# A change to a kernel

A Trainium2 kernel in raw Bass. Each change is traced through the code before it is run; then its result is given, and at the end why.

## The inputs

From the reference program:

~~~python
D_MODEL = 1024
BATCH = 1
SEQ = 512
DEPTH = 1
DEC_BATCH = 1
DEC_SEQ = 64
PAST_LEN = 128
CHUNK = 64
Q_BLOCK = 128
ROPE_THETA = 500000.0
EPS = 1e-6
H_A = 8
Q_LORA = 384
KV_LORA = 256
QK_NOPE = 64
QK_ROPE = 32
V_A = 128
MLA_SCALE = 1.0 / math.sqrt(QK_NOPE + QK_ROPE)
H_B = 8
D_B = 64
V_B = 2 * D_B
ROT_B = D_B // 4
DIFF_SCALE = 1.0 / math.sqrt(D_B)
N_GROUPS = 4
EXP_PER_GROUP = 8
N_EXPERTS = N_GROUPS * EXP_PER_GROUP
TOP_K_IN_GROUP = 2
D_EXPERT = 256
D_PLE = 256
IN_SIZES = (Q_LORA, KV_LORA, QK_ROPE, H_B * 2 * D_B, H_B * 2 * D_B, H_B * V_B, D_MODEL, D_MODEL)
IN_COLS = sum(IN_SIZES)
IN_OFFSETS = tuple(sum(IN_SIZES[:i + 1]) for i in range(len(IN_SIZES) - 1))
kernel_name = 'hybrid_mla_diffattn_hmoe_stream_step'
~~~

The reference program's inputs, by name, type and shape:

~~~text
x_prompt: float32 [1, 512, 1024]
x_sample: float32 [1, 64, 1024]
p_prompt: float32 [1, 1, 512, 256]
p_sample: float32 [1, 1, 64, 256]
cache_mla_ckv: float32 [1, 1, 128, 256]
cache_mla_krope: float32 [1, 1, 128, 32]
cache_diff_k: float32 [1, 1, 128, 8, 2, 64]
cache_diff_v: float32 [1, 1, 128, 8, 128]
g_mix: float32 [1, 1024]
w_in: float32 [1, 1024, 5792]
g_q_lat: float32 [1, 384]
w_uq: float32 [1, 384, 768]
g_kv_lat: float32 [1, 256]
w_uk: float32 [1, 256, 512]
w_uv: float32 [1, 256, 1024]
g_mla_qn: float32 [1, 64]
g_mla_qr: float32 [1, 32]
g_mla_kn: float32 [1, 64]
g_mla_kr: float32 [1, 32]
g_diff_q: float32 [1, 64]
g_diff_k: float32 [1, 64]
lambda_q1: float32 [1, 64]
lambda_k1: float32 [1, 64]
lambda_q2: float32 [1, 64]
lambda_k2: float32 [1, 64]
g_diff_sub: float32 [1, 128]
w_out: float32 [1, 1024, 1024]
g_ffn: float32 [1, 1024]
w_router_grp: float32 [1, 1024, 4]
b_router_grp: float32 [1, 4]
w_router_exp: float32 [1, 1024, 32]
b_router_exp: float32 [1, 32]
w_exp_in: float32 [1, 32, 1024, 512]
w_exp_out: float32 [1, 32, 256, 1024]
g_ple: float32 [1, 1024]
w_ple_gate: float32 [1, 1024, 1024]
w_ple_proj: float32 [1, 256, 1024]
~~~

## The kernel

This version passes the check below. Parts that the changes do not touch are left out, as marked.

~~~python
import math
from contextlib import ExitStack
import numpy as np
import concourse.bass as bass
from concourse import mybir
F32 = mybir.dt.float32
F32R = mybir.dt.float32r
I32 = mybir.dt.int32
U32 = mybir.dt.uint32
ACT = mybir.ActivationFunctionType
ALU = mybir.AluOpType
AX = mybir.AxisListType
P = 128
D = 1024
SEQ, DEC, PAST = 512, 64, 128
CHUNK = 64
PT = SEQ // P
TILES = PT + 1
ROWS = [P] * PT + [DEC]
# ... lines 20 to 24 left out
H = 8
QL, KVL, NOPE, RD = 384, 256, 64, 32
HD = NOPE + RD
MLA_SCALE = 1.0 / math.sqrt(HD)
DB = 64
VB = 128
# ... lines 31 to 33 left out
NG, EPG = 4, 8
NE = NG * EPG
DE = 256
DP = 256
NBLK = NE + (2 * (SEQ + DEC) - NE) // P
REAL = SEQ + DEC
# ... lines 40 to 43 left out
    def __init__(self, name, kind, src, col, width, kt, tiles, lhs, split, half=0):
        self.name, self.kind, self.src, self.col, self.width = name, kind, src, col, width
        self.kt, self.tiles, self.lhs, self.split, self.half = kt, tiles, lhs, split, half
def plan():
    columns, at = {}, 0
# ... lines 49 to 61 left out
    latent = [Item("uk", "norm", "w_uk", 0, 512, 2, TILES + 1, "ckv", False), uv[0], uq[0], uv[1], uq[1]]
# ... lines 63 to 66 left out
def number(keys):
    return {k: i for i, k in enumerate(keys)}
def trunk(nc, a, o):
    first, latent, outp, ple = plan()
    phases = [first, latent, outp, ple]
    items = [c for ph in phases for c in ph]
    start = {id(ph): sum(len(x) for x in phases[:i]) for i, ph in enumerate(phases)}
    units = number([(i, t) for i, c in enumerate(items) for t in range(c.tiles)])
# ... lines 75 to 81 left out
    EG, ERING = 12, 6
# ... lines 83 to 86 left out
    tgroups = [("x", t, s) for t in range(TILES) for s in range(2)]
# ... lines 88 to 97 left out
    tg = number(tgroups)
    with ExitStack() as ctx:
        def sb(name, shape, dt=F32, c=ctx):
            return c.enter_context(nc.sbuf_tensor(name, shape, dt))
        def sem(name):
            return ctx.enter_context(nc.semaphore(name))
        def dram(name, shape, dt=F32):
            return nc.dram_tensor(name, shape, dt, kind="Internal").ap()
        acc = ctx.enter_context(nc.psum_tensor("acc", [P, 6, 512], F32))
        tp = ctx.enter_context(nc.psum_tensor("tp", [P, 2, 512], F32))
        va_rows = dram("va_rows", [TOK + P, D])
        hn_rows = dram("hn_rows", [REAL, D])
# ... lines 110 to 115 left out
        grow = sb("grow", [P, D])
# ... lines 117 to 119 left out
        zs = sb("zs", [P, 6, 512])
        sq = sb("sq", [P, 512])
# ... lines 122 to 154 left out
        expert_of = sb("expert_of", [1, NBLK + 2], I32)
        n_blocks = sb("n_blocks", [1, 2], I32)
        row_in = sb("row_in", [P, 2, 1], I32)
        row_out = sb("row_out", [P, 2, 1], I32)
# ... lines 159 to 165 stand in the diff
        iota = sb("iota", [P, 320], c=route)
# ... lines 167 to 173 stand in the diff
        elo = sb("elo", [P, ERING, D], F32R, c=moe)
        xg = sb("xg", [P, 2, D], c=moe)
        xhi = sb("xhi", [P, 2, 8, P], F32R, c=moe)
# ... lines 177 to 183 left out
        ptok = sb("ptok", [P, TILES, DP], c=tail)
        phi = sb("phi", [P, 2, TOK], F32R, c=tail)
        plo = sb("plo", [P, 2, TOK], F32R, c=tail)
# ... lines 187 to 193 stand in the diff
        ss_z = [part(0, 48), part(48, 48)]
        r_z = [part(96, 48), part(144, 48)]
        ss_x, r_x = part(192, 5), part(200, 5)
# ... lines 197 to 205 left out
        zeroed = sem("zeroed")
        hi_done, lo_done, w_used = sem("hi_done"), sem("lo_done"), sem("w_used")
        z_done, z_copied = sem("z_done"), sem("z_copied")
        sq_done, ss_done, rstd_done, y_done = sem("sq_done"), sem("ss_done"), sem("rstd_done"), sem("y_done")
        t_done, t_copied, hi_copied, pt_copied = sem("t_done"), sem("t_copied"), sem("hi_copied"), sem("pt_copied")
# ... lines 211 to 219 left out
        comb_done = {p: sem(f"comb_done_{p}") for p in "ba"}
        sqo_done, ro_done = sem("sqo_done"), sem("ro_done")
        merged_done = sem("merged_done")
# ... lines 223 to 233 stand in the diff
            if tg[key] >= 2:
                wait_group_copied(eng, tgroups[tg[key] - 2])
        def dmas_of(i):
# ... lines 237 to 246 left out
        def kas(t):
            flat = [pr, prT, qz][max(t - 3, 0)][:, :, :, :].rearrange("p a b c -> p (a b c)")
            at = t * H * HD if t < 4 else 0
            return flat[:, at:at + H * HD]
        def wait_slot_free(eng, i, t):
            before = [n for n in range(i) if uses_zs(n) and items[n].tiles > t]
# ... lines 253 to 279 left out
        def y_norm_of_phase(ph):
            return sum(c.tiles for x in phases[:phases.index(ph) + 1] for c in x if c.kind == "norm")
        hi_index = number([k for k in tgroups if k[0] in ("x", "merged", "pe", "hp")])
        y_index = number([(i, t) for i, c in enumerate(items) if c.kind in ("norm", "residual", "ple")
# ... lines 284 to 298 left out
        def wait_ring_free(eng, n):
# ... lines 300 to 302 left out
            if (i, g) in inner_granules:
                eng.wait_ge(w_used, inner_granules[(i, g)] + 1)
            else:
                eng.wait_ge(z_done, units[(i, items[i].tiles - 1)] + 1)
# ... lines 307 to 315 stand in the diff
            sem("logits_done"), sem("grp_shift"), sem("grp_exp"), sem("exp2_in"), sem("exp2_out"))
        hot_done, rank_done, plan_in, plan_done, routed = (
            sem("hot_done"), sem("rank_done"), sem("plan_in"), sem("plan_done"), sem("routed"))
        ld_e = [sem(f"ld_e{j}") for j in range(EG)]
        ld_xg = [sem(f"ld_xg{j}") for j in range(2)]
        hi_e, lo_e, used_e, t_e, thi_e, tlo_e = (sem("hi_e"), sem("lo_e"), sem("used_e"), sem("t_e"), sem("thi_e"),
                                                 sem("tlo_e"))
# ... lines 323 to 332 left out
        ORDER = [(0, g) for g in range(4)] + [(1, g) for g in range(4)] + [(0, 4), (0, 5), (1, 4), (1, 5)]
        residual_last = start[id(outp)] + 1
        ple_first = start[id(ple)]
        def late_sync(sp):
            for dst, src in ((w_r[:, :, 0:NG], a["w_rg"].rearrange("(k p) n -> p k n", p=P)),
# ... lines 338 to 342 left out
                             (before[:, :], a["c_before"])):
                sp.dma_start(dst, src).then_inc(ld_late, 16)
# ... lines 345 to 367 stand in the diff
                        sp.wait_ge(lo_e, i * EG + (q + 1))
                    load_pair(i * 2 + 2, range(ERING), halved)
                    with sp.If(i * 2 + 2 < n):
# ... lines 371 to 377 stand in the diff
                sp.dma_start(ysum[0:ROWS[t], t % 2, :, :],
                             y_rows.rearrange("(j n) d -> n j d", j=2)[t * P:t * P + ROWS[t], :, :]
                             ).then_inc(ld_y[t % 2], 16)
                sp.dma_start(ptok[0:ROWS[t], t, :], a["p"][t * P:t * P + ROWS[t], :]).then_inc(ld_p, 16)
            for i, g in every[RAW:]:
                load_granule(sp, i, g)
        def late_tensor(pe, turn, run):
# ... lines 385 to 395 stand in the diff
                mm.then_inc(logits_done, 1)
            pe.wait_ge(hot_done, 1)
            pe.wait_ge(ones_set, 1)
            for t in range(TILES):
                for u in range(t + 1):
                    pe.matmul(acc[:, t, 0:NE], (before if u == t else ones)[:, :], R["hot"][:, u, :],
                              start=(u == 0), stop=(u == t))
            for u in range(TILES):
                mm = pe.matmul(acc[:, 5, 0:NE], ones[:, :], R["hot"][:, u, :], start=(u == 0), stop=(u == TILES - 1))
            mm.then_inc(rank_done, 1)
            pe.wait_ge(plan_in, 1)
            for n in range(2 * TILES):
                mm = pe.matmul(acc[:, 0, 0:3 * NBLK], R["in_block"][:, n, :], R["what"][:, n, :], start=(n == 0),
                               stop=(n == 2 * TILES - 1))
            mm.then_inc(plan_done, 1)
# ... lines 411 to 424 left out
            with pe.Fori(0, PAIRS) as i:
                with pe.If(i * 2 < n):
                    def bank_free(g):
                        pe.wait_ge(tlo_e, i * 6 + (g + 3))
                    def product(q, out, lhs, n0, n1, first_, last_):
                        for x, w in ((0, 0), (0, 1), (1, 0)):
                            mm = pe.matmul(out, lhs[x], (ehi, elo)[w][:, q % ERING, n0:n1],
                                           start=(first_ and x + w == 0), stop=(last_ and x == 1))
                        return mm
                    def hidden(b):
                        pe.wait_ge(tlo_e, i * 6 + (1, 3)[b])
                        for g in range(4):
                            q = 4 * b + g
                            pe.wait_ge(lo_e, i * EG + (q + 1))
                            for k in range(2):
                                kk = 2 * g + k
                                mm = product(q, acc[:, b, :], (xhi[:, b, kk, :], xlo[:, b, kk, :]), 512 * k,
# ... lines 442 to 455 left out
                    def outputs(b, group):
# ... lines 457 to 459 left out
                        for k in range(2):
                            q = 8 + 2 * b + k
                            pe.wait_ge(lo_e, i * EG + (q + 1))
                            for half in range(2):
                                mm = product(q, acc[:, 2 + 2 * b + half, :], (ghi[:, b, k, :], glo[:, b, k, :]),
# ... lines 465 to 505 left out
        def squares_of_h(act, after, done, dst):
            for t in range(TILES):
                after(t)
                if t:
                    act.wait_ge(done, t)
# ... lines 511 to 523 stand in the diff
            def halve_tokens(b, s, bank):
                act.activation(xhi[:, b, 4 * s:4 * s + 4, :], tp[:, bank, :].rearrange("p (k r) -> p k r", r=P),
                               ACT.Copy).then_inc(thi_e, 1)
            for q in range(2):
                act.wait_ge(ld_e[q], 16)
# ... lines 529 to 532 left out
            for q in range(2, ERING):
                act.wait_ge(ld_e[q], 16)
                halve_weights(q)
            with act.Fori(0, PAIRS) as i:
                with act.If(i * 2 < n):
                    def split(q, next_=0):
                        act.wait_ge(ld_e[q], i * 16 + 16 * (1 + next_))
# ... lines 540 to 547 left out
                    def turned_g(b, group):
                        act.wait_ge(t_e, i * 6 + (group + 5))
                        act.activation(ghi[:, b, :, :], tp[:, group % 2, 0:DE].rearrange("p (k r) -> p k r", r=P),
                                       ACT.Copy).then_inc(thi_e, 1)
                    def result(b):
                        act.wait_ge(used_e, i * EG + (2 * b + 10))
# ... lines 554 to 558 left out
            squares_of_h(act, lambda t: act.wait_ge(y_added, t + 1), f_sq, ss_f)
            for t in range(TILES):
                halve_hi("pe", 0, t, 2, phi)
            for t in range(TILES):
                for s in range(2):
                    halve_hi("hp", s, t, 4, lhi2)
            run(ple)
        R, at = {}, 0
        for name, shape in (("lg", (TILES, 8)), ("m8", (TILES, 8)), ("le", (TILES, NE)), ("v8", (TILES, 8)),
# ... lines 568 to 574 stand in the diff
            names = "abc"[:len(shape)]
            if len(shape) > 1:
                v = v.rearrange(f"p ({' '.join(names)}) -> p {' '.join(names)}", **dict(zip(names, shape)))
            R[name] = v
            at += n
        R["i8"] = rt[:, at:at + 8 * TILES].bitcast(U32).rearrange("p (a b) -> p a b", b=8)
# ... lines 581 to 589 stand in the diff
        R["oh_blk"] = rt[:, at:at + 10 * NBLK].rearrange("p (a b) -> p a b", b=NBLK)
# ... lines 591 to 623 stand in the diff
            link(dve.tensor_tensor(R["le"], lgt[:, :, NG:NG + NE],
                                   b_r[:, NG:NG + NE].unsqueeze(1).broadcast_to([P, TILES, NE]), ALU.add))
            link(dve.tensor_tensor(R["lg"][:, :, 0:NG], lgt[:, :, 0:NG],
                                   b_r[:, 0:NG].unsqueeze(1).broadcast_to([P, TILES, NG]), ALU.add))
            for t in range(TILES):
                ins = dve.max(R["m8"][:, t, :], R["lg"][:, t, :])
            link(ins)
            dve.tensor_tensor(R["shifted"], R["lg"][:, :, 0:NG], R["m8"][:, :, 0:1].broadcast_to([P, TILES, NG]),
                              ALU.subtract).then_inc(grp_shift, 1)
# ... lines 633 to 645 left out
            dve.tensor_tensor(R["d2"], R["v8"][:, :, 1], R["v8"][:, :, 0], ALU.subtract).then_inc(exp2_in, 1)
# ... lines 647 to 650 left out
                ins = dve.tensor_copy(R["idx"][:, j, :], R["i8"][:, :, j])
            link(ins)
            for j in range(2):
                ins = dve.tensor_tensor(R["hot1"][:, j, :, :],
                                        R["idx"][:, j, :].unsqueeze(2).broadcast_to([P, TILES, NE]),
                                        io_e.unsqueeze(1).broadcast_to([P, TILES, NE]), ALU.is_equal)
            link(ins)
            for j in range(2):
                ins = dve.tensor_tensor(R["hot1"][:, j, :, :], R["hot1"][:, j, :, :],
                                        token[:, :, 1:2].broadcast_to([P, TILES, NE]), ALU.mult)
            link(ins)
            dve.tensor_tensor(R["hot"], R["hot1"][:, 0, :, :], R["hot1"][:, 1, :, :], ALU.add).then_inc(hot_done, 1)
            dve.wait_ge(grp_exp, 1)
            link(dve.tensor_reduce(R["gsum"], R["e_grp"], AX.X, ALU.add))
            link(dve.reciprocal(R["gsum"], R["gsum"]))
            dve.wait_ge(exp2_out, 1)
            link(dve.tensor_scalar(R["d2"], R["e2"], 1.0, None, ALU.add))
            link(dve.reciprocal(R["d2"], R["d2"]))
# ... lines 669 to 682 stand in the diff
            for j in range(2):
                ins = dve.tensor_reduce(R["slot"][:, j * TILES:j * TILES + TILES], R["hot1"][:, j, :, :], AX.X,
                                        ALU.add)
            link(ins)
            for j in range(2):
                ins = dve.tensor_tensor(R["slot"][:, j * TILES:j * TILES + TILES],
                                        R["slot"][:, j * TILES:j * TILES + TILES], token[:, :, 2], ALU.add)
            link(ins)
            n2 = 2 * TILES
            link(dve.tensor_tensor(R["ge"], io_blk.unsqueeze(1).broadcast_to([P, n2, NBLK + 1]),
                                   R["slot"].unsqueeze(2).broadcast_to([P, n2, NBLK + 1]), ALU.is_le))
            dve.tensor_tensor(R["oh_blk"], R["ge"][:, :, 0:NBLK], R["ge"][:, :, 1:NBLK + 1], ALU.subtract)
            link(dve.tensor_reduce(R["nge"], R["ge"], AX.X, ALU.add))
            link(dve.scalar_tensor_tensor(R["slot"], R["nge"], -float(P), R["slot"], ALU.mult, ALU.add))
            link(dve.tensor_scalar(R["slot"], R["slot"], float(P), None, ALU.add))
            dve.tensor_tensor(R["in_block"], R["slot"].unsqueeze(2).broadcast_to([P, n2, P]),
                              io128.unsqueeze(1).broadcast_to([P, n2, P]), ALU.is_equal)
            for j in range(2):
# ... lines 701 to 703 left out
                link(dve.tensor_tensor(what[:, :, 0:NBLK], ohb, tok, ALU.mult))
                dve.scalar_tensor_tensor(what[:, :, NBLK:2 * NBLK], ohb, float(REAL * j), what[:, :, 0:NBLK],
                                         ALU.mult, ALU.add)
# ... lines 707 to 722 stand in the diff
            link(dve.tensor_scalar(R["pl"][:, 1, :], pl3[:, 1, :], 0.0, 4.0 * NASSIGN, ALU.is_equal, ALU.mult))
            link(dve.tensor_tensor(R["pl"][:, 1, :], pl3[:, 1, :], R["pl"][:, 1, :], ALU.add))
            link(dve.tensor_scalar(R["pl"][:, 1, :], R["pl"][:, 1, :], -1.0, None, ALU.add))
# ... lines 726 to 734 left out
            def halve_weights(q):
                dve.tensor_tensor(elo[:, q % ERING, :], raw_e[:, q, :], ehi[:, q % ERING, :].bitcast(F32),
                                  ALU.subtract).then_inc(lo_e, 1)
# ... lines 738 to 749 left out
            with dve.Fori(0, PAIRS) as i:
                with dve.If(i * 2 < n):
# ... lines 752 to 764 left out
                    def result(b):
# ... lines 766 to 768 left out
                        dve.tensor_scalar(ye[:, b, 512:D], acc[:, 3 + 2 * b, :], gate_in[:, b, :], None,
                                          ALU.mult).then_inc(yd_e, 1)
                    for b in range(2):
                        dve.wait_ge(ya_e, i * 2 + (b + 1))
                        dve.wait_ge(yd_e, i * 2 + (b + 1))
                        dve.tensor_copy(gate_in[:, b, :], gate_of[:, ds(i * 2 + b, 1)]).then_inc(gate_e, 1)
                    steps_of_pair(split, turned, product, turned_g, result)
            for t in range(TILES):
# ... lines 777 to 779 left out
                dve.tensor_tensor(h[0:rows, t, :], h[0:rows, t, :], ysum[0:rows, t % 2, 1, :],
                                  ALU.add).then_inc(y_added, 1)
            for t in range(TILES):
                halve_lo("pe", 0, t, 2, phi, plo)
            dve.wait_ge(ld_g, 32)
            dve.wait_ge(f_rstd, 1)
# ... lines 786 to 792 stand in the diff
                        halve_lo("hp", s, t - 1, 4, lhi2, llo2)
            for s in range(2):
                halve_lo("hp", s, TILES - 1, 4, lhi2, llo2)
# ... lines 796 to 808 stand in the diff
            for b in range(2):
                pool.tensor_copy(row_in[:, b, :], src_row[:, b:b + 1]).then_inc(own_e, 1)
# ... lines 811 to 854 left out
            for t in range(TILES):
                pool.wait_ge(y_done, y_index[(ple_first + 3, t)] + 1)
                dst = o["y_p"][t * P:t * P + P, :] if t < PT else o["y_s"]
# ... lines 858 to 863 left out
        def load_granule(sp, i, g):
# ... lines 865 to 867 left out
            src = a[c.src].rearrange("(k p) n -> p k n", p=P)[:, 2 * g:2 * g + 2, c.col:c.col + c.width]
# ... lines 869 to 941 left out
        def _(pe):
            pe.wait_ge(ld_start, 32)
            def turn(key, blocks, rows=P, cols=P, pitch=P):
                wait_bank_for(pe, key)
                bank = tg[key] % 2
                for j, src in enumerate(blocks):
                    last = pe.transpose(tp[0:cols, bank, j * P:j * P + rows], src, ident[0:rows, 0:rows])
                last.then_inc(t_done, 1)
            def multiply(i, between):
# ... lines 951 to 954 left out
                for g in range(steps):
                    if c.split:
                        pe.wait_ge(lo_done, granules[(i, g)] + 1)
                    for t in range(c.tiles):
# ... lines 959 to 966 left out
                        if c.split:
                            for k in range(2):
                                n = granules[(i, g)] % RING
                                kk = 2 * g + k
                                L, W = {"x": (lhi, llo), "pe": (phi, plo)}.get(lo_name, (lhi2, llo2)), (whi, wlo)
# ... lines 972 to 975 left out
                        else:
                            L = {"q_lat": q_latT, "ckv": ckvT}[c.lhs]
                            W = {"w_uq": w_uq, "w_uk": w_uk, "w_uv": w_uv}[c.src]
# ... lines 979 to 1023 left out
            def attention(ph, maps):
                name = "attn_" + ph
                def scores(n):
# ... lines 1027 to 1033 left out
                    for c in range(maps):
                        bank = score_bank(ph, n, c)
                        lhs = qz[:, n % QZ, c, 0:ROWS[t]] if ph == "b" else qT[:, hd, t * P:t * P + ROWS[t]]
                        mm = pe.matmul(acc[0:ROWS[t], bank, 0:nk], lhs, kT[:, hd, k0:k0 + nk],
                                       start=True, stop=(t == PT))
                        if t < PT:
                            mm = pe.matmul(acc[:, bank, nk - CHUNK:nk], mask[:, 0:P], mask[:, P:P + CHUNK],
                                           start=False, stop=True)
                    mm.then_inc(s_done[ph], 1)
                def turn_probs(n):
# ... lines 1044 to 1050 left out
                    at = 0
# ... lines 1052 to 1056 left out
                def values(n):
# ... lines 1058 to 1066 left out
                    for j, (slot, nk, _) in enumerate(kt_):
                        mm = pe.matmul(acc[0:ROWS[t], 4 + n % 2, 0:VB], prT[0:nk, n % 2, j, 0:ROWS[t]],
# ... lines 1069 to 1105 left out
        def _(act):
            own = [0]
            def link(ins):
                own[0] += 1
                ins.then_inc(act_own, 1)
                act.wait_ge(act_own, own[0])
            def split_hi(i, g):
                c, n = items[i], granules[(i, g)]
                act.wait_ge(ld_raw[n % RAW], 16 * (n // RAW + 1))
# ... lines 1115 to 1123 stand in the diff
                        wait_slot_free(act, i, t)
                        func = ACT.Sigmoid if c.kind == "ple" else ACT.Copy
                        act.activation(zs[:, t, 0:c.width], src, func).then_inc(z_copied, 1)
                    elif c.name == "uv":
                        act.wait_ge(outz[t], 16 * out_count(i - 1, t))
                        act.activation(uv_tile(t), src, ACT.Copy).then_inc(z_copied, 1)
                    elif c.kind == "gate":
                        at = (0 if c.name == "ga" else D) + 512 * c.half
                        act.activation(gates[:, t, at:at + 512], src, ACT.Sigmoid).then_inc(z_copied, 1)
                    else:
                        act.activation(pj[:, t, 512 * c.half:512 * c.half + 512], src,
                                       ACT.Copy).then_inc(z_copied, 1)
            def squares(i):
                c = items[i]
                if c.kind != "norm":
                    return
                for t in range(c.tiles):
                    act.wait_ge(z_copied, units[(i, t)] + 1)
# ... lines 1142 to 1153 stand in the diff
                        split_hi(i, 1)
                    if i - 1 in ids:
# ... lines 1156 to 1161 stand in the diff
                               tp[:, tg[(name, t, s)] % 2, 0:n * P].rearrange("p (k r) -> p k r", r=P),
                               ACT.Copy).then_inc(hi_copied, 1)
            for t in range(TILES):
                act.wait_ge(ld_x[t], 16)
                if t == 0:
                    act.wait_ge(zeroed, 1)
                if t:
                    act.wait_ge(x_sq, t)
                act.activation(zs[:, 0:2, :].rearrange("p a b -> p (a b)"), gates[:, t, 0:D], ACT.Square,
                               accum_out=ss_x[:, t:t + 1]).then_inc(x_sq, 1)
# ... lines 1172 to 1177 left out
            def attention(ph, maps):
# ... lines 1179 to 1205 left out
                def square_out(n):
# ... lines 1207 to 1211 left out
                    act.activation(sq[0:rows, 0:VB], acc[0:rows, 4 + n % 2, 0:VB], ACT.Square,
                                   accum_out=ss_o[0:rows, t * H + hd:t * H + hd + 1]).then_inc(sqo_done, 1)
# ... lines 1214 to 1234 left out
        def _(dve):
            own = [0]
            def link(ins):
                own[0] += 1
                ins.then_inc(dve_own, 1)
                dve.wait_ge(dve_own, own[0])
# ... lines 1241 to 1278 left out
            def sums_of(i):
# ... lines 1280 to 1288 left out
                for t in range(c.tiles):
                    dve.wait_ge(sq_done, y_norm[(i, t)] + 1)
                    at = t * total
# ... lines 1292 to 1304 left out
            def normalise(i, tiles):
# ... lines 1306 to 1311 left out
                for t in tiles:
# ... lines 1313 to 1327 left out
                    at = 0
# ... lines 1329 to 1335 left out
                    for g, nm in zip(gs, names):
                        dst = grouped(z, g) if c.name != "uk" else keys[:, :, 0:NOPE]
# ... lines 1338 to 1345 left out
                        ins = rotate(t, grouped(z, gs[1]), 4, RD // 2)
                    else:
# ... lines 1348 to 1364 stand in the diff
                        dve.wait_ge(z_copied, units[(i, t)] + 1)
                        link(dve.tensor_tensor(pj[:, t, cols], pj[:, t, cols], zs[:, t, :], ALU.mult))
                        dve.tensor_tensor(h[:, t, cols], h[:, t, cols], pj[:, t, cols], ALU.add).then_inc(y_done, 1)
            def run(ph):
                ids = list(phase_items(ph))
# ... lines 1370 to 1475 left out
            for t in range(TILES):
                dve.wait_ge(sub_done, t + 1)
                dve.tensor_tensor(gates[:, t, 0:D], gates[:, t, 0:D], gates[:, t, D:2 * D],
                                  ALU.add).then_inc(merged_done, 1)
            for t in range(TILES):
# ... lines 1481 to 1487 stand in the diff
            def link(ins):
                own[0] += 1
                ins.then_inc(pool_own, 1)
                pool.wait_ge(pool_own, own[0])
            def inverse_rms(dst, src, n, size, eps_scale=1.0):
                f = eps_scale
                link(pool.tensor_scalar(src, src, 1.0 / (size * f), EPS / f, ALU.mult, ALU.add))
                return pool.tensor_tensor(dst, src, neghalf[:, 0:n], ALU.pow)
# ... lines 1496 to 1498 left out
            pool.memset(gates[DEC:P, PT, 0:D], 0.0).then_inc(zeroed, 1)
            pool.wait_ge(zeroed, 1)
# ... lines 1501 to 1504 left out
            def factors(i):
                c, gs, m = items[i], groups(i), normitems[i]
                total = sum(g[1] for g in gs)
                if m >= 2:
                    before = list(normitems)[m - 2]
                    pool.wait_ge(y_done, y_index[(before, items[before].tiles - 1)] + 1)
                for t in range(c.tiles):
                    pool.wait_ge(ss_done, y_norm[(i, t)] + 1)
                    at = t * total
# ... lines 1514 to 1579 left out
        half = r // 2
# ... lines 1581 to 1633 left out
~~~

## The check

Each version is built for the chip and then run in the instruction-level simulator with its race detector on. The run must end, and the outputs must be finite and agree with the reference within bounds. A version can fail by a data race, a semaphore race, a deadlock, NaN or inf, wrong values, a read of memory that it has not written, or a refusal by the build. The simulator fills memory that was never written with NaN and refuses most reads of bytes that still belong to an earlier tile.

## Change 1, to the kernel above

~~~diff
--- before.py
+++ after.py
@@ -159,7 +159,7 @@
         gate_in = sb("gate_in", [P, 2, 1])
         raw_e = sb("raw_e", [P, EG, D])
         route = ExitStack()
-        xn = sb("xn", [P, 2, D], c=route)
+        xn = sb("xn", [P, TILES, D], c=route)
         xnT = sb("xnT", [P, 2, 8, P], c=route)
         w_r = sb("w_r", [P, 8, NG + NE], c=route)
         b_r = sb("b_r", [P, NG + NE], c=route)
@@ -167,7 +167,8 @@
         token = sb("token", [P, TILES, 3], c=route)
         before = sb("before", [P, P], c=route)
         ones = sb("ones", [P, P], c=route)
-        rt = sb("rt", [P, 3008], c=route)
+        rt = sb("rt", [P, 3168], c=route)
+        big = sb("big", [P, 2 * TILES * (P + NBLK + 1)], c=route)
         route.close()
         moe = ExitStack()
         ehi = sb("ehi", [P, ERING, D], F32R, c=moe)
@@ -187,7 +188,6 @@
         ysum = raw_e[:, 0:4, :].rearrange("p (b j) n -> p b j n", b=2)
         hp = raw_e[:, 4:6, :]
         pj = raw_e[:, 6:11, :]
-        grow2 = raw_e[:, 11, :]
         tail.close()
         def part(at, n):
             return small[:, at:at + n]
@@ -223,11 +223,13 @@
         sub_done = sem("sub_done")
         ld_h = sem("ld_h")
         dve_own, act_own, pool_own = sem("dve_own"), sem("act_own"), sem("pool_own")
-        copied = number([k for k in tgroups if k[0] not in ("attn_b", "attn_a")])
+        copied = number([k for k in tgroups if k[0] not in ("attn_b", "attn_a", "hn")])
         pt = number([k for k in tgroups if k[0] in ("attn_b", "attn_a")])
         def wait_group_copied(eng, key):
             if key in copied:
                 eng.wait_ge(t_copied, copied[key] + 1)
+            elif key[0] == "hn":
+                eng.wait_ge(hn_copied, 2 * key[1] + key[2] + 1)
             else:
                 eng.wait_ge(pt_copied, pt[key] + 1)
         def wait_bank_for(eng, key):
@@ -307,9 +309,10 @@
         def phase_items(ph):
             return range(start[id(ph)], start[id(ph)] + len(ph))
         ds = bass.ds
-        ss_h, r_h = part(320, 5), part(328, 5)
+        ss_h, sum_h, r_h = part(368, 10), part(320, 5), part(328, 5)
         ss_f, r_f = part(336, 5), part(344, 5)
-        h_sq, h_rstd, hn_done, hn_sent = sem("h_sq"), sem("h_rstd"), sem("hn_done"), [sem(f"hn_sent{j}") for j in range(2)]
+        h_sq, h_rstd, hn_done, hn_sent = sem("h_sq"), sem("h_rstd"), sem("hn_done"), sem("hn_sent")
+        hn_copied = sem("hn_copied")
         ld_g, ld_late = sem("ld_g"), sem("ld_late")
         ones_set = sem("ones_set")
         logits_done, grp_shift, grp_exp, exp2_in, exp2_out = (
@@ -345,23 +348,28 @@
             every = [(i, g) for i in phase_items(ple) for g in range(items[i].kt // 2)]
             for i, g in every[:RAW]:
                 load_granule(sp, i, g)
+            def load_expert(e, q):
+                g = ORDER[q][1]
+                if g < 4:
+                    sp.dma_start(raw_e[:, q, :].rearrange("p (k n) -> p k n", k=2),
+                                 a["w_ei"][ds(e * D + 2 * g * P, 2 * P), :].rearrange("(k p) n -> p k n", p=P)
+                                 ).then_inc(ld_e[q], 16)
+                else:
+                    sp.dma_start(raw_e[:, q, :], a["w_eo"][ds(e * DE + (g - 4) * P, P), :]).then_inc(ld_e[q], 16)
+            for q in range(EG):
+                load_expert(ORDER[q][0], q)
+            for t in range(TILES):
+                sp.wait_ge(hn_done, t + 1)
+                sp.dma_start(hn_rows[t * P:t * P + ROWS[t], :], xn[0:ROWS[t], t, :]).then_inc(hn_sent, 16)
+            sp.dma_start(grow[:, :], a["g_ple"].partition_broadcast(P)).then_inc(ld_g, 16)
             sp.wait_ge(routed, 1)
             n = sp.value_load(n_blocks[0:1, 0:1], min_val=1, max_val=NBLK)
-            def load_pair(first_block, queue, before=None):
+            def load_pair(first_block, queue, before):
                 e = [sp.value_load(expert_of[0:1, ds(first_block + j, 1)], min_val=0, max_val=NE - 1)
                      for j in range(2)]
                 for q in queue:
-                    b, g = ORDER[q]
-                    if g < 4:
-                        src = a["w_ei"][ds(e[b] * D + 2 * g * P, 2 * P), :].rearrange("(k p) n -> p k n", p=P)
-                        dst = raw_e[:, q, :].rearrange("p (k n) -> p k n", k=2)
-                    else:
-                        src = a["w_eo"][ds(e[b] * DE + (g - 4) * P, P), :]
-                        dst = raw_e[:, q, :]
-                    if before:
-                        before(q)
-                    sp.dma_start(dst, src).then_inc(ld_e[q], 16)
-            load_pair(0, range(EG))
+                    before(q)
+                    load_expert(e[ORDER[q][0]], q)
             with sp.Fori(0, PAIRS) as i:
                 with sp.If(i * 2 < n):
                     def halved(q):
@@ -371,7 +379,6 @@
                         load_pair(i * 2 + 2, range(ERING, EG), halved)
                     sp.sem_inc(sp_steps, 1)
             sp.wait_ge(moe_done, 1)
-            sp.dma_start(grow2, a["g_ple"].partition_broadcast(P)).then_inc(ld_g, 16)
             for t in range(TILES):
                 if t >= 2:
                     sp.wait_ge(y_added, t - 1)
@@ -385,11 +392,11 @@
             for t in range(TILES):
                 pe.wait_ge(hn_done, t + 1)
                 for s in range(2):
-                    turn(("hn", t, s), [xn[:, t % 2, j * P:j * P + P] for j in range(4 * s, 4 * s + 4)])
+                    turn(("hn", t, s), [xn[:, t, j * P:j * P + P] for j in range(4 * s, 4 * s + 4)])
                 if t == 0:
                     pe.wait_ge(ld_late, 16 * 7)
                     pe.wait_ge(z_copied, units[(residual_last, TILES - 1)] + 1)
-                pe.wait_ge(t_copied, copied[("hn", t, 1)] + 1)
+                wait_group_copied(pe, ("hn", t, 1))
                 for k in range(8):
                     mm = pe.matmul(acc[:, t, 0:NG + NE], xnT[:, t % 2, k, :], w_r[:, k, :], start=(k == 0),
                                    stop=(k == 7))
@@ -511,13 +518,19 @@
                 act.activation(zs[:, 4:6, :].rearrange("p a b -> p (a b)"), h[:, t, :], ACT.Square,
                                accum_out=dst[:, t:t + 1]).then_inc(done, 1)
         def late_scalar(act, link, halve_hi, run):
-            squares_of_h(act, lambda t: act.wait_ge(y_done, y_index[(residual_last, TILES - 1)] + 1), h_sq, ss_h)
+            for t in range(TILES):
+                for s in range(2):
+                    act.wait_ge(t_done, tg[("hn", t, s)] + 1)
+                    if t >= 2:
+                        act.wait_ge(logits_done, t - 1)
+                    act.activation(xnT[:, t % 2, 4 * s:4 * s + 4, :],
+                                   tp[:, tg[("hn", t, s)] % 2, :].rearrange("p (k r) -> p k r", r=P),
+                                   ACT.Copy).then_inc(hn_copied, 1)
             act.wait_ge(grp_shift, 1)
             act.activation(R["e_grp"], R["shifted"], ACT.Exp).then_inc(grp_exp, 1)
             act.wait_ge(exp2_in, 1)
             act.activation(R["e2"], R["d2"], ACT.Exp).then_inc(exp2_out, 1)
             act.wait_ge(routed, 1)
-            act.wait_ge(h_sq, TILES)
             n = act.value_load(n_blocks[0:1, 0:1], min_val=1, max_val=NBLK)
             def halve_weights(q):
                 act.activation(ehi[:, q % ERING, :], raw_e[:, q, :], ACT.Copy).then_inc(hi_e, 1)
@@ -568,7 +581,7 @@
                             ("shifted", (TILES, NG)), ("e_grp", (TILES, NG)), ("pen", (TILES, NG)),
                             ("gsum", (TILES,)), ("gidx", (TILES,)), ("d2", (TILES,)), ("e2", (TILES,)),
                             ("idx", (2, TILES)), ("w", (2, TILES)), ("hot1", (2, TILES, NE)), ("hot", (TILES, NE)),
-                            ("cnt", (NE,)), ("cum", (NE,)), ("startof", (NE,)), ("slot", (2 * TILES,)),
+                            ("cnt", (NE,)), ("cum", (NE,)), ("startof", (NE,)), ("later", (TILES, NE)), ("slot", (2 * TILES,)),
                             ("nge", (2 * TILES,))):
             n = int(np.prod(shape))
             v = rt[:, at:at + n]
@@ -581,9 +594,8 @@
         at += 8 * TILES
         base = at
         R["slotbase"] = rt[:, at:at + TILES * NE].rearrange("p (a b) -> p a b", b=NE)
-        big = xn[:, :, :].rearrange("p a b -> p (a b)")
         R["in_block"] = big[:, 0:2 * TILES * P].rearrange("p (a b) -> p a b", b=P)
-        R["ge"] = big[:, 1280:1280 + 10 * (NBLK + 1)].rearrange("p (a b) -> p a b", b=NBLK + 1)
+        R["ge"] = big[:, 2 * TILES * P:2 * TILES * (P + NBLK + 1)].rearrange("p (a b) -> p a b", b=NBLK + 1)
         bigT = xnT[:, :, :, :].rearrange("p a b c -> p (a b c)")
         R["what"] = bigT[:, 0:10 * 3 * NBLK].rearrange("p (a b) -> p a b", b=3 * NBLK)
         at = base + TILES * NE
@@ -591,33 +603,20 @@
         at += 10 * NBLK
         R["pl"] = rt[:, at:at + 3 * NBLK].rearrange("p (a b) -> p a b", b=NBLK)
         at += 3 * NBLK
-        R["tmp"] = rt[:, at:at + NBLK * NE // 2]
-        at += NBLK * NE // 2
-        assert at <= 3008, at
-        assert 1280 + 10 * (NBLK + 1) <= 2 * D
-        def late_vector(dve, link, halve_lo, run):
+        R["tmp"] = rt[:, at:at + (NBLK - NE) * NE]
+        at += (NBLK - NE) * NE
+        assert at <= 3168, at
+        def late_vector(dve, link, halve_lo, run, add_residual):
             io128, io_blk, io_e = iota[:, 0:P], iota[:, P:P + NBLK + 1], iota[:, 192:192 + NE]
             dve.wait_ge(ld_g, 16)
-            dve.wait_ge(h_rstd, 1)
-            def copy_hn(t):
-                for s in range(2):
-                    dve.wait_ge(t_done, tg[("hn", t, s)] + 1)
-                    if t >= 2:
-                        dve.wait_ge(logits_done, t - 1)
-                    dve.tensor_copy(xnT[:, t % 2, 4 * s:4 * s + 4, :],
-                                    tp[:, tg[("hn", t, s)] % 2, :].rearrange("p (k r) -> p k r", r=P)
-                                    ).then_inc(t_copied, 1)
-            for t in range(TILES):
+            for t in range(TILES + 2):
+                if t < TILES:
+                    add_residual(residual_last, t)
                 if t >= 2:
-                    dve.wait_ge(hn_sent[t % 2], 16 * (t // 2))
-                dve.scalar_tensor_tensor(xn[:, t % 2, :], h[:, t, :], r_h[:, t:t + 1], grow[:, :], ALU.mult,
-                                         ALU.mult).then_inc(hn_done, 1)
-                if t >= 1:
-                    copy_hn(t - 1)
-            copy_hn(TILES - 1)
+                    dve.wait_ge(h_rstd, t - 1)
+                    dve.scalar_tensor_tensor(xn[:, t - 2, :], h[:, t - 2, :], r_h[:, t - 2:t - 1], grow[:, :],
+                                             ALU.mult, ALU.mult).then_inc(hn_done, 1)
             dve.wait_ge(ld_late, 16 * 7)
-            for j in range(2):
-                dve.wait_ge(hn_sent[j], 16 * ((TILES - j + 1) // 2))
             dve.wait_ge(logits_done, TILES)
             lgt = acc[:, 0:TILES, 0:NG + NE]
             dve.memset(R["lg"], -3e38)
@@ -669,14 +668,19 @@
             link(dve.tensor_tensor(R["w"][:, 0, :], R["d2"], R["gsum"], ALU.mult))
             dve.tensor_tensor(R["w"][:, 1, :], R["w"][:, 0, :], R["e2"], ALU.mult)
             dve.wait_ge(rank_done, 1)
-            link(dve.tensor_scalar(R["cnt"], acc[:, 5, 0:NE], 0.0, None, ALU.is_gt))
-            for m in range(1, -(-(SEQ + DEC) // P)):
+            dve.tensor_scalar(R["later"], acc[:, 0:TILES, 0:NE], float(P), None, ALU.is_ge)
+            link(dve.tensor_scalar(R["cnt"], acc[:, 5, 0:NE], float(P), None, ALU.is_gt))
+            for m in range(2, -(-(SEQ + DEC) // P)):
                 link(dve.scalar_tensor_tensor(R["cnt"], acc[:, 5, 0:NE], float(P * m), R["cnt"], ALU.is_gt, ALU.add))
             link(dve.tensor_tensor_scan(R["cum"], ones[:, 0:NE], R["cnt"], 0.0, ALU.mult, ALU.add))
             link(dve.tensor_tensor(R["startof"], R["cum"], R["cnt"], ALU.subtract))
-            link(dve.tensor_scalar(R["startof"], R["startof"], float(P), None, ALU.mult))
-            link(dve.tensor_tensor(R["slotbase"], acc[:, 0:TILES, 0:NE],
-                                   R["startof"].unsqueeze(1).broadcast_to([P, TILES, NE]), ALU.add))
+            link(dve.tensor_scalar(R["startof"], R["startof"], float(NE - 1), None, ALU.add))
+            link(dve.tensor_tensor(R["startof"], R["startof"], io_e, ALU.subtract))
+            link(dve.tensor_tensor(R["later"], R["later"], R["startof"].unsqueeze(1).broadcast_to([P, TILES, NE]),
+                                   ALU.mult))
+            link(dve.tensor_tensor(R["later"], R["later"], io_e.unsqueeze(1).broadcast_to([P, TILES, NE]), ALU.add))
+            link(dve.scalar_tensor_tensor(R["slotbase"], R["later"], float(P), acc[:, 0:TILES, 0:NE], ALU.mult,
+                                          ALU.add))
             for j in range(2):
                 ins = dve.tensor_tensor(R["hot1"][:, j, :, :], R["hot1"][:, j, :, :], R["slotbase"], ALU.mult)
             link(ins)
@@ -707,16 +711,16 @@
                 ins = dve.tensor_tensor(what[:, :, 2 * NBLK:3 * NBLK], ohb,
                                         R["w"][:, j, :].unsqueeze(2).broadcast_to([P, TILES, NBLK]), ALU.mult)
             ins.then_inc(plan_in, 1)
-            for half in range(2):
-                nb = NBLK // 2
-                cmp_ = R["tmp"].rearrange("p (b e) -> p b e", e=NE)
-                link(dve.scalar_tensor_tensor(cmp_, R["cum"].unsqueeze(1).broadcast_to([P, nb, NE]), float(P),
-                                              io_blk[:, half * nb:half * nb + nb].unsqueeze(2).broadcast_to(
-                                                  [P, nb, NE]), ALU.mult, ALU.is_le))
-                link(dve.tensor_reduce(R["ge"][:, 0, half * nb:half * nb + nb], cmp_, AX.X, ALU.add))
-            link(dve.tensor_scalar(R["ge"][:, 0, 0:NBLK], R["ge"][:, 0, 0:NBLK], float(NE - 1), None, ALU.min))
-            link(dve.tensor_copy(expert_of[:, 0:NBLK], R["ge"][0:1, 0, 0:NBLK]))
-            dve.tensor_copy(n_blocks[:, 0:1], R["cum"][0:1, NE - 1:NE])
+            more = NBLK - NE
+            cmp_ = R["tmp"].rearrange("p (b e) -> p b e", e=NE)
+            link(dve.scalar_tensor_tensor(cmp_, R["cum"].unsqueeze(1).broadcast_to([P, more, NE]), float(P),
+                                          io_blk[:, 0:more].unsqueeze(2).broadcast_to([P, more, NE]), ALU.mult,
+                                          ALU.is_le))
+            link(dve.tensor_reduce(R["ge"][:, 0, 0:more], cmp_, AX.X, ALU.add))
+            link(dve.tensor_scalar(R["ge"][:, 0, 0:more], R["ge"][:, 0, 0:more], float(NE - 1), None, ALU.min))
+            dve.tensor_copy(expert_of[:, 0:NE], io_e[0:1, :])
+            dve.tensor_copy(expert_of[:, NE:NBLK], R["ge"][0:1, 0, 0:more])
+            dve.tensor_scalar(n_blocks[:, 0:1], R["cum"][0:1, NE - 1:NE], float(NE), None, ALU.add)
             dve.wait_ge(plan_done, 1)
             pl3 = acc[:, 0, 0:3 * NBLK].rearrange("p (a b) -> p a b", b=NBLK)
             dve.tensor_scalar(R["pl"][:, 0, :], pl3[:, 0, :], -1.0, 0.0, ALU.add, ALU.max)
@@ -786,7 +790,7 @@
             for t in range(TILES):
                 if t >= 2:
                     dve.wait_ge(t_done, tg[("hp", t - 2, 1)] + 1)
-                dve.scalar_tensor_tensor(hp[:, t % 2, :], h[:, t, :], r_f[:, t:t + 1], grow2, ALU.mult,
+                dve.scalar_tensor_tensor(hp[:, t % 2, :], h[:, t, :], r_f[:, t:t + 1], grow[:, :], ALU.mult,
                                          ALU.mult).then_inc(fn_done, 1)
                 if t >= 1:
                     for s in range(2):
@@ -796,13 +800,13 @@
             run(ple)
         def late_gpsimd(pool, link, inverse_rms):
             pool.memset(ones[:, :], 1.0).then_inc(ones_set, 1)
-            pool.wait_ge(h_sq, TILES)
-            inverse_rms(r_h, ss_h, TILES, D).then_inc(h_rstd, 1)
-            for t in range(TILES):
-                pool.wait_ge(hn_done, t + 1)
-                pool.dma_start(hn_rows[t * P:t * P + ROWS[t], :], xn[0:ROWS[t], t % 2, :]).then_inc(hn_sent[t % 2], 16)
-            for j in range(2):
-                pool.wait_ge(hn_sent[j], 16 * ((TILES - j + 1) // 2))
+            for t in range(TILES):
+                pool.wait_ge(h_sq, TILES + t + 1)
+                link(pool.tensor_tensor(sum_h[:, t:t + 1], ss_h[:, 2 * t:2 * t + 1], ss_h[:, 2 * t + 1:2 * t + 2],
+                                        ALU.add))
+                inverse_rms(r_h[:, t:t + 1], sum_h[:, t:t + 1], 1, D).then_inc(h_rstd, 1)
+                pool.wait_ge(h_rstd, t + 1)
+            pool.wait_ge(hn_sent, 16 * TILES)
             pool.sem_inc(left_e, 2)
             pool.wait_ge(routed, 1)
             n = pool.value_load(n_blocks[0:1, 0:1], min_val=1, max_val=NBLK)
@@ -1115,9 +1119,11 @@
                 wait_ring_free(act, n)
                 act.activation(whi[:, n % RING, :, 0:c.width], raw[:, n % RAW, :, 0:c.width],
                                ACT.Copy).then_inc(hi_done, 1)
-            def copy_out(i):
+            def copy_out(i, tiles=range(TILES + 1)):
                 c = items[i]
-                for t in range(c.tiles):
+                for t in tiles:
+                    if t >= c.tiles:
+                        continue
                     act.wait_ge(z_done, units[(i, t)] + 1)
                     src = acc[:, t, 0:c.width]
                     if uses_zs(i):
@@ -1142,12 +1148,25 @@
                     if y_norm[(i, t)] >= 1:
                         act.wait_ge(ss_done, y_norm[(i, t)])
                     act.activation(sq[:, 0:c.width], zs[:, t, 0:c.width], ACT.Square).then_inc(sq_done, 1)
+            def square_residual(i, t):
+                n, half = y_index[(i, t)], items[i].half
+                act.wait_ge(y_done, n + 1)
+                if t or half:
+                    act.wait_ge(h_sq, TILES * half + t)
+                act.activation(sq[:, :], h[:, t, 512 * half:512 * half + 512], ACT.Square,
+                               accum_out=ss_h[:, 2 * t + half:2 * t + half + 1]).then_inc(h_sq, 1)
             def run(ph):
                 ids = list(phase_items(ph))
                 for i in ids + [ids[-1] + 1]:
                     steps = items[i].kt // 2 if i in ids and items[i].split else 0
                     if steps > 0:
                         split_hi(i, 0)
+                    if i - 1 == residual_last:
+                        for t in range(TILES + 1):
+                            copy_out(i - 1, [t])
+                            if t:
+                                square_residual(i - 1, t - 1)
+                        continue
                     if i - 1 in ids:
                         copy_out(i - 1)
                     if steps > 1:
@@ -1156,6 +1175,10 @@
                         squares(i - 1)
                     for g in range(2, steps):
                         split_hi(i, g)
+                    if i - 1 == start[id(outp)] and i in ids:
+                        act.wait_ge(ss_done, y_norm_of_phase(latent))
+                        for t in range(TILES):
+                            square_residual(i - 1, t)
             def halve_hi(name, s, t, n, hi):
                 act.wait_ge(t_done, tg[(name, t, s)] + 1)
                 act.activation(hi[:, 4 * s:4 * s + n, t * P:t * P + P],
@@ -1348,17 +1371,19 @@
                         link(ins)
                         ins = rotate(t, z.rearrange("p (n s) -> p n s", s=DB)[:, :, 0:ROT], 8, ROT // 2)
                     ins.then_inc(y_done, 1)
+            def add_residual(i, t):
+                if (i, t) == (start[id(outp)], 0):
+                    dve.wait_ge(ld_h, 16 * TILES)
+                    dve.wait_ge(zeroed, 2)
+                dve.wait_ge(z_copied, units[(i, t)] + 1)
+                hh = h[:, t, 512 * items[i].half:512 * items[i].half + 512]
+                dve.tensor_tensor(hh, hh, zs[:, t, :], ALU.add).then_inc(y_done, 1)
             def finish(i, tiles):
                 c = items[i]
                 normalise(i, tiles)
-                if c.kind == "residual":
+                if c.kind == "residual" and i != residual_last:
                     for t in tiles:
-                        if (i, t) == (start[id(outp)], 0):
-                            dve.wait_ge(ld_h, 16 * TILES)
-                            dve.wait_ge(zeroed, 2)
-                        dve.wait_ge(z_copied, units[(i, t)] + 1)
-                        hh = h[:, t, 512 * c.half:512 * c.half + 512]
-                        dve.tensor_tensor(hh, hh, zs[:, t, :], ALU.add).then_inc(y_done, 1)
+                        add_residual(i, t)
                 if c.kind == "ple":
                     for t in tiles:
                         cols = slice(512 * c.half, 512 * c.half + 512)
@@ -1481,7 +1506,7 @@
                 for s in range(2):
                     halve_lo("merged", s, t, 4, lhi2, llo2)
             run(outp)
-            late_vector(dve, link, halve_lo, run)
+            late_vector(dve, link, halve_lo, run, add_residual)
         @block.gpsimd
         def _(pool):
             own = [0]
~~~

### Trace

1. The hunks in order.
   - Allocation: `xn` goes from 2 to `TILES` = 5 slots, `rt` from 3008 to 3168, and `big` is new, no longer a view of `xn`.
   - `grow2`, a view of `raw_e`, is dropped.
   - `copied` loses the "hn" groups, whose bank waits now use `hn_copied`.
   - `ss_h` becomes 10 columns at 368 and `sum_h` is new. `hn_sent` becomes one semaphore.
   - SP: the first expert loads precede `routed`, SP sends `xn` to `hn_rows`, and `g_ple` is loaded into `grow`.
   - PE: indexes `xn[:, t, ...]`.
   - ACT: copies "hn" banks to `xnT`. `squares_of_h` for `h_sq` is replaced by `square_residual`.
   - Views: `later`, `ge`, `tmp`.
   - DVE: residual adds are interleaved with normalisation, the `hn_sent` waits are removed, and the block plan is new.
   - Pool: computes a per-tile rms, no longer sends, and waits `hn_sent`.
   - `copy_out`, `run`, `add_residual` and `finish` are restructured.

2. Block plan. NBLK = 32 + (1152 − 32)//128 = 40. `cnt` now counts blocks beyond the first: `> 128`, then m = 2, 3, 4. An expert gets at most 576 tokens, so at most 4 extra blocks. Nine extras in total would need over 9·128 = 1152 tokens, so 8 suffice. For rank < 128, `later` = 0 and the base is rank + 128e. For rank 128 and above, `later*(start+31-e)+e` = start + 31, giving block 32 + start at rank 128. `expert_of[32+b]` counts experts with cum ≤ b, which matches, and `n_blocks` = 32 + cum. The values close.

3. Space and views. `rt` gains 160 for `later` and loses 640 − 256 = 384 in `tmp`, so the assert holds. `big` has 1280 + 410 = 1690 columns, exactly 2·5·169. Route grows by 12288 + 640 + 6760 = 19688 bytes, to about 51.8 KB. The overlay `moe` already holds `ehi` 24576, `elo` 24576, `xg` 8192 and `xhi` 8192, which is 65536. The peak does not move.

4. "hn" turns. ACT increments `hn_copied` ten times in order (t, s), and PE waits `2*t+s+1`. For t = 2 ACT waits `logits_done` ≥ 1, so `xnT` slot 0 has been read. For t = 4 it waits for 3. The last DVE `t_copied` increments for "hn" went together with their entries in `copied`, so the numbering agrees.

5. Is there a cycle among DVE, ACT and Pool? DVE at t = 0 waits `z_copied` for tile 0, and ACT copies tile 0 then tile 1 before `square_residual(0)`. DVE adds tiles 0, 1, 2 and then waits `h_rstd` ≥ 1. Pool needs `h_sq` ≥ 6, which is five from half 0 plus tile 0 of half 1. ACT gives that after copying tile 1. At ACT's last trip, t = 5, `if t >= c.tiles: continue` skips the copy and tile 4 is squared. Pool's last wait is 10. No cycle appears.

6. `ss_h` pairs columns 2t and 2t+1, one per half, and Pool adds them after both squares. `sq` is protected by `act.wait_ge(ss_done, y_norm_of_phase(latent))`. Columns 368 to 377 of `small` depend on an omitted width.

7. `grow`. SP loads `g_ple` only after `hn_done` reached 5, so every DVE read of the old gain has finished. DVE's later `wait_ge(ld_g, 32)` needs both loads. This closes.

8. Early expert loads. Blocks 0 and 1 belong to experts 0 and 1, so `load_expert(ORDER[q][0], q)` picks the right weights. The views `ysum`, `hp` and `pj` of `raw_e` are filled in the printed lines after `moe_done` or in the ple phase. Other users, if any, are omitted.

9. `hn_rows`. SP's five DMAs each add 16, and Pool waits 80 before it goes on to gather. The DRAM side is ordered.

10. What orders the SBUF side of those DMAs, the reads of `xn`? After `route.close()`, `ehi` is the first allocation of `moe`, so it starts where `xn` started. Each `ehi` slot is 4096 bytes, as is each `xn` tile: `ehi[:, 0..4]` lies on `xn[:, 0..4]`, and `ehi[:, 5]` on half of `xnT`. Before the change, DVE waited both `hn_sent[j]` before writing `big`, hence before `routed`. Anyone passing `routed` therefore knew the sends were done. Those waits are removed.

11. Follow the first `ehi` write. ACT runs `act.wait_ge(routed, 1)`, loads `n`, then `for q in range(2): act.wait_ge(ld_e[q], 16)`, followed by omitted lines in which the first two slots are presumably halved, since the next printed loop starts at q = 2. `halve_weights(0)` writes `ehi[:, 0, :]`, the bytes of `xn[:, 0, :]`. `ld_e[0]` belongs to a load issued by SP before the sends, so it says nothing of them. The Trainium skill's DMA page states that DMAs on one queue are not ordered in completion and that only the full semaphore count shows completion.

12. Does `routed` imply the sends some other way? DVE's printed path waits `h_rstd`, `ld_late`, `logits_done`, the exp semaphores, `rank_done` and `plan_done`. These do not descend from `hn_sent`. The only printed waiter on `hn_sent` is Pool, which then does `pool.sem_inc(left_e, 2)` and itself waits `routed`. A chain back to ACT could come only through `left_e`, or later through the gather and PE's `t_e`. Slots 2 to 5 may lie behind such a chain in the omitted lines. For slots 0 and 1 no printed wait supplies it. The increment by 2 resembles a credit for two blocks, whose waits are omitted.

13. In time the send usually ends long before the plan does, so values would come out right. A detector that looks for ordering would still find the DMA read of `xn[:, 0]` and ACT's write of `ehi[:, 0]` unordered.

14. Remaining overlaps. `what` in `xnT` and `in_block` are read by PE before `plan_done`, which DVE awaits. `ge` at the end of `big` falls under `xg`, which Pool fills only after `routed`. These stand behind the DVE chain.

15. Weighing. The plan arithmetic, semaphore counts, bank rotation and space all close. The one fault found is the lost order between SP's sends out of `xn` and the first `ehi` writes, which removing DVE's `hn_sent` waits opened. It would be reported as a data race, unless an omitted `left_e` wait precedes those writes. The forecast is a data race.

Verdict before the run: it fails with a data race (chance of passing: 36 in 100).

### Result

The version failed with a data race.

~~~text
RaceCondition: Single-core race (core 0)
WRITE(ehi) without proper synchronization with prior op READ(xn) that updates hn_sent to 16, but this WRITE only waited on hn_sent >= 0. The prior op is SDMA packets on HWDGE queue of SP (qSPDynamicHW) engines 0,1,2,3,4,5,6,7,8,9,10,11,12,13,14,15 (#144 on engine 0).
Prior Instruction I-286 :  SP DMACopy wait:S[hn_done]>=1 out=[dt.float32@hn_rows_set:[[1024, 128], [1, 1024]]] in=[dt.float32@xn_set:[[5120, 128], [1, 1024]]] queue=qSPDynamicHW mode=Copy oob_is_err=True cce_op=AluOpType.bypass single_packet=False ant_dge_precooked=True  update:S[hn_sent]+=16
Current Instruction I-6167 : ACT Activation wait:S[ld_e0]>=16 out=[dt.float32r@ehi_set:[[6144, 128], [1, 1024]]] in=[dt.float32@raw_e_set:[[12288, 128], [1, 1024]], 0, 1, 0] func=ActivationFunctionType.Copy  update:S[hi_e]++1
~~~

## Trying a fix

Steps 10 to 12 found this fault. I-286 is SP's send of `xn` tile 0, raising `hn_sent` to 16; I-6167 is ACT's first `ehi` write, holding `ld_e0` at 16 but `hn_sent` only at 0. ACT must wait for every send.

~~~diff
--- before.py
+++ after.py
@@ -532,4 +532,5 @@
             act.activation(R["e2"], R["d2"], ACT.Exp).then_inc(exp2_out, 1)
             act.wait_ge(routed, 1)
+            act.wait_ge(hn_sent, 16 * TILES)
             n = act.value_load(n_blocks[0:1, 0:1], min_val=1, max_val=NBLK)
             def halve_weights(q):
~~~

The five sends total 80, so the new wait proves all their `xn` reads complete before any `ehi` write. SP issues them before waiting for `routed`, so no cycle arises. `elo` starts 24576 bytes into the overlay, beyond `xn`, and Pool already waits for 80 before gathering. The remaining risk is a second race in the early expert loads or left-out lines that this one hid; a pass is likely. Chance of passing: 85 in 100.

The patched version failed with a data race.

~~~text
RaceCondition: Single-core race (core 0)
WRITE(sq) without proper synchronization with prior op WRITE(sq) which is Activation instruction #890, but this WRITE is only synchronized with Activation instructions through #884.
Prior Instruction I-6367 : ACT Activation wait:S[h_sq]>=5 out=[dt.float32@sq_set:[[512, 128], [1, 512]], dt.float32@small_set+369:[[512, 128], [1, 1]]] in=[dt.float32@h_set+512:[[5120, 128], [1, 512]], 0, 1, 0] func=ActivationFunctionType.Square  update:S[h_sq]++1
Current Instruction I-6374 : ACT Activation wait:S[h_sq]>=6 out=[dt.float32@sq_set:[[512, 128], [1, 512]], dt.float32@small_set+371:[[512, 128], [1, 1]]] in=[dt.float32@h_set+1536:[[5120, 128], [1, 512]], 0, 1, 0] func=ActivationFunctionType.Square  update:S[h_sq]++1
~~~

### A second try, on top of the first

The first fault is gone: the run passed the `ehi` write, and a second fault that it hid now shows. I-6367 and I-6374 square tiles 0 and 1 of half 1 into `sq`, with sums to `small` columns 369 and 371, but stand after the expert phase's I-6167. They are repeats. `phases` puts `ple` directly after `outp`, so in `run(ple)` the first `i` is `ple_first` and `i - 1` equals `residual_last`. The change's `if i - 1 == residual_last:` lacks the `i - 1 in ids` test and fires again. `h_sq` already stands at 10, so waits for 5 and 6 are met by old increments and do not order the two `sq` writes. The branch must run only in its own phase.

~~~diff
--- before.py
+++ after.py
@@ -1163,5 +1163,5 @@
                     if steps > 0:
                         split_hi(i, 0)
-                    if i - 1 == residual_last:
+                    if i - 1 in ids and i - 1 == residual_last:
                         for t in range(TILES + 1):
                             copy_out(i - 1, [t])
~~~

In `run(outp)` the last trip still has `i - 1` in `ids`, so copies and squares interleave as intended, and `h_sq` ends at 10. In `run(ple)` the first trip skips the branch and goes on as before the change. The sibling condition for half 0 already tests `i in ids`. What remains is a further fault in the last phase, whose lines are partly left out; the first gain reload and `h` reads look ordered. Chance of passing: 88 in 100.

The patched version passed the check.

The pass confirms both patches together: with the wait alone, the repeat in `run(ple)` still failed. The guard was not run alone, and the patched version was not run on a chip. Both cure their faults and keep the change. The wait takes in all five sends, so ACT gives up overlapping its first halving with the later ones. The second cause takes it as fact that `outp` holds two items; that length is left out.

## Why change 1 failed

The deciding rule is in the Trainium skill's DMA page: only the full completion count shows that a DMA has finished, and queue order is no substitute. Before the change DVE waited for both `hn_sent[j]` ahead of the plan, so `routed` implied that the sends were done.

The second fault has its own rule: a wait for at least a count that earlier increments have already passed orders nothing that comes after them.

A chip has the same missing order, so a slow send could store overwritten `xn` bytes in `hn_rows`; whether timing would expose it was not run.

The trace in hindsight. Steps 10 to 12 decided the first fault. The first message settles the open doubt in step 12: no omitted `left_e` wait ordered the send before the `ehi` write.

Step 15, "semaphore counts ... all close", is false: the run after the first try met a second race in ACT's squares, from a repeat that would bring `h_sq` to 15 instead of 10. Steps 5 and 6 followed only `run(outp)`: step 6's statement that `sq` is protected does not hold for the repeat, whose writes to `sq` are the ones that raced. The patched version passed with both edits.

Step 11's slots 0 and 1 and step 12's slots 2 to 5 leaned on left-out lines; step 13's timing is a guess.

To carry over. When a change removes waits on a DMA that reads a buffer, find every later buffer allocated over those bytes and check that each engine's first write there is still ordered after the DMA's full count, by its own wait or through a wait on another engine. When a loop gains a special case keyed to one item, run it for every call, including the next phase's first trip.
